# A change to a kernel

A Trainium2 kernel in Tile. Each change is traced through the code before it is run; then its result is given, and at the end why.

## The inputs

From the reference program:

~~~python
D_MODEL = 1024
BATCH = 1
SEQ = 512
DEPTH = 1
DEC_BATCH = 8
DEC_SEQ = 8
PAST_LEN = 1024
PAGE_SIZE = 128
N_DA_HEADS = 4
DA_DK = 64
DA_DV = 128
DA_WIDTH = N_DA_HEADS * DA_DV
QK_WIDTH = N_DA_HEADS * 2 * DA_DK
N_SG_GROUPS = 4
SG_CH = (D_MODEL - DA_WIDTH) // N_SG_GROUPS
SG_WIDTH = N_SG_GROUPS * SG_CH
CHUNK = 128
IN_WIDTH = 2 * QK_WIDTH + DA_WIDTH + 2 * SG_WIDTH
MIX_WIDTH = DA_WIDTH + SG_WIDTH
N_BUCKETS = 32
MAX_DISTANCE = 128
Q_BLOCK = 128
N_EXPERT_GROUPS = 4
EXPERTS_PER_GROUP = 4
N_EXPERTS = N_EXPERT_GROUPS * EXPERTS_PER_GROUP
TOP_K_IN_GROUP = 2
D_EXPERT = 512
N_MOD = 6
EPS = 1e-6
kernel_name = "hymba_diffattn_gmlp_hmoe_step"
_first_inputs = setup_inputs
_narrow_inputs = setup_inputs
~~~

The reference program's inputs, by name, type and shape:

~~~text
x_prompt: float32 [1, 512, 1024]
x_sample: float32 [8, 8, 1024]
c_prompt: float32 [1, 1024]
c_sample: float32 [8, 1024]
cache_k: float32 [80, 1, 128, 4, 128]
cache_v: float32 [80, 1, 128, 4, 128]
page_table: int32 [8, 8]
w_ada: float32 [1, 1024, 6144]
b_ada: float32 [1, 6144]
w_in: float32 [1, 1024, 2560]
w_o: float32 [1, 1024, 1024]
lam_q1: float32 [1, 64]
lam_k1: float32 [1, 64]
lam_q2: float32 [1, 64]
lam_k2: float32 [1, 64]
g_subln: float32 [1, 128]
rel_bias: float32 [32, 4]
g_sg_ln: float32 [1, 4, 128]
b_sg_ln: float32 [1, 4, 128]
w_s: float32 [1, 4, 128, 128]
b_s: float32 [1, 4, 128]
w_rg: float32 [1, 1024, 4]
b_rg: float32 [1, 4]
w_re: float32 [1, 1024, 16]
b_re: float32 [1, 16]
w_gate: float32 [1, 16, 1024, 512]
w_up: float32 [1, 16, 1024, 512]
w_down: float32 [1, 16, 512, 1024]
g_final: float32 [1024]
~~~

## The kernel

This version passes the check below. Parts that the changes do not touch are left out, as marked.

~~~python
import math
from contextlib import ExitStack
import numpy as np
import concourse.bass as bass
import concourse.tile as tile
from concourse import mybir
from concourse._compat import with_exitstack
F32 = mybir.dt.float32
F32R = mybir.dt.float32r
I32 = mybir.dt.int32
AF = mybir.ActivationFunctionType
ALU = mybir.AluOpType
AX = mybir.AxisListType
PSUM = bass.MemoryType.PSUM
DRAM = bass.MemoryType.DRAM
D = 1024
NTOK = 576
EPS = 1e-6
# ... lines 19 to 23 left out
NMID = 6
NSMALL = NMID + 3
NSTAT = 2 * NBIG + NSMALL
NOVER = 24
NJOB = NSTAT + NOVER
AHEAD = 5
FIRST = 5
FB = 2
SPJ = 6
TK = 7.4
# ... lines 34 to 39 stand in the diff
    nf = np.maximum(n, 1).astype(np.float32)
    large = MAX_EXACT + (np.log(nf / np.float32(MAX_EXACT)) / np.float32(np.log(128 / MAX_EXACT))
                         * np.float32(32 - MAX_EXACT)).astype(np.int32)
    large = np.minimum(large, 31)
    return np.where(n < MAX_EXACT, n, large)
class _Cols:
    def __init__(self):
        self.parts = []
        self.at = {}
        self.n = 0
    def add(self, name, a):
        a = np.asarray(a, np.float32)
        full = np.zeros((128, a.shape[1]), np.float32)
        full[:a.shape[0]] = a
        self.at[name] = (self.n, self.n + a.shape[1], a.shape[0])
        self.parts.append(full)
        self.n += a.shape[1]
def _constants():
    c, d = _Cols(), _Cols()
    i = np.arange(128)
    c.add("ident", np.eye(128))
# ... lines 61 to 69 left out
    c.add("iota_r", np.tile(i, (128, 1)))
    c.add("iota_j", np.tile(np.arange(NOVER), (128, 1)))
    row = 128 * np.arange(5)[None] + i[:, None]
    c.add("pair", np.concatenate([row + 1, row + NTOK + 1], 1))
    c.add("trash", i[:, None] + NTOK + 1)
    c.add("tile", np.concatenate([np.tile(i[:, None] // 64, NMID), np.tile(i[:, None] // 32, NSMALL - NMID)], 1))
# ... lines 76 to 99 left out
    return c.at, d.at, np.concatenate(c.parts, 1), np.concatenate(d.parts, 1)
_AT, _AT_START, _CONST, _START = _constants()
@with_exitstack
def step_kernel(ctx, tc, a, dbg=None):
    nc = tc.nc
    (x_prompt, x_sample, c_prompt, c_sample, cache_k, cache_v, page_table, w_ada, b_ada, w_in, w_o,
     lam_q1, lam_k1, lam_q2, lam_k2, g_subln, rel_bias, g_sg_ln, b_sg_ln, w_s, b_s, w_rg, b_rg,
     w_re, b_re, w_gate, w_up, w_down, g_final, consts, start,
     y_prompt, y_sample, nk_prompt, nv_prompt, nk_sample, nv_sample, nsgv_sample) = a
    V, A, G, S = nc.vector, nc.scalar, nc.gpsimd, nc.sync
    keep = tc.keep_in_program_order
    def pool(name, bufs=1, stack=ctx, **kw):
        return stack.enter_context(tc.tile_pool(name=name, bufs=bufs, **kw))
    front, early, decode, first = (ctx.enter_context(ExitStack()) for _ in range(4))
    banks = ctx.enter_context(ExitStack())
    con = pool("con")
    dram = pool("dram", space=DRAM)
    def ring(p, n, tag):
        return lambda name, dt=F32: p.tile([128, n], dt, tag=tag, name=name)
    page = ring(pool("rc", 5), 1024, "c")
    half = ring(pool("rt", 6), 512, "t")
    small_tiles = pool("rs", 4)
    mid = pool("mid")
    pslot = ring(pool("rp", 7, side="right"), 2048, "p")
    wpage = ring(pool("rw", 6, front, side="right"), 1024, "w")
    ph = pool("ph", 1, early, side="right")
    pd = pool("pd", 1, decode)
    kslot = ring(pool("rk", 4, decode), 1024, "k")
    vslot = ring(pool("rv", 3, first), 2048, "v")
    def tiny(shape, name, dt=F32, bufs=4):
        return small_tiles.tile(shape, dt, name=name, bufs=bufs)
    kinds = {}
    def open_banks(**n):
        banks.close()
        kinds.clear()
        for kind, bufs in n.items():
            kinds[kind] = pool("p" + kind, bufs, banks, space=PSUM, reuse_waits="tile")
    def bank(kind, name="bank"):
        kind = kind if kind in kinds else "w"
        return kinds[kind].tile([128, 512], F32, tag=kind, name=name)
    open_banks(acc=4, w=4)
    def rows_of(row, n, parts=128):
        return bass.AP(tensor=row.tensor, offset=row.offset, ap=[[0, parts], [1, n]])
    blob = con.tile([128, _CONST.shape[1]], F32, name="blob")
    startt = vslot("startt")
    def C(name):
        table, at = (startt, _AT_START) if name in _AT_START else (blob, _AT)
        lo, hi, rows = at[name]
        return table[:rows, lo:hi]
    clock, loaded, done, pinned = 0.0, 0.0, {}, False
    def on_pe(op, out, a, *rest, **kw):
        nonlocal clock
        rows, n = out.shape[0], math.prod(out.shape[1:])
        clock += max(n, 32) / 2400 * (1 if a.dtype == F32R else 4 * min(rows, 128) / 128 if rows in (32, 64) else 4 if op is
                                      nc.tensor.matmul else 2)
        ins = op(out, a, *rest, **kw)
        if pinned:
            keep(ins)
# ... lines 158 to 165 left out
    def in_turn(*streams):
        nonlocal clock
        live = [[g, 0.0] for g in streams]
        while live:
            ready = [done.get(s[1], math.inf) if not isinstance(s[1], float) else s[1] for s in live]
            n = next((n for n, t in enumerate(ready) if t <= clock), None)
            if n is None:
# ... lines 173 to 175 left out
            try:
                wait = next(live[n][0])
# ... lines 178 to 180 left out
    crow = page("crow")[:9]
# ... lines 182 to 185 left out
    for t in range(4):
        xin.append(wpage("x"))
        S.dma_start(xin[t], x_prompt[0, t * 128:(t + 1) * 128])
    xs = page("xs")[:64]
    S.dma_start(xs, x_sample.rearrange("b q d -> (b q) d"))
    bias0 = half("bias0").rearrange("p (q f) -> p q f", q=4)
    for g in range(4):
        row = b_ada[0:1, g // 2 * 1024 + g % 2 * 128:]
        A.dma_start(bias0[32 * g:32 * g + 32],
                    bass.AP(tensor=row.tensor, offset=row.offset, ap=[[0, 32], [256, 4], [1, 128]]))
    ident, ones = C("ident"), C("ones")
    mhalf = con.tile([128, 8], F32, name="mhalf")
    G.memset(mhalf, -0.5)
    def rsqrt(src, parts, n, scale):
        t = tiny([128, 8], "rsq")
        V.tensor_scalar(t[:parts, :n], src, scale, EPS, op0=ALU.mult, op1=ALU.add)
        r = tiny([128, 8], "rsr")
        G.tensor_tensor(r[:parts, :n], t[:parts, :n], mhalf[:parts, :n], op=ALU.pow)
        return r[:parts, :n]
    def split(raw, h, l):
        A.copy(h, raw)
        return V.tensor_tensor(l, raw, h, op=ALU.subtract)
    pc = bank("w")
    for k in range(8):
        T.transpose(pc[:, k * 9:(k + 1) * 9], crow[:, k * 128:(k + 1) * 128], ident[:9, :9])
    cT = ph.tile([128, 8, 32], F32, name="cT")
    V.memset(cT, 0.0)
    ce = tiny([128, 72], "ce", bufs=1)
    A.activation(ce, pc[:, :72], AF.Exp, scale=-1.0)
    V.tensor_scalar(ce, ce, 1.0, None, op0=ALU.add)
# ... lines 216 to 226 left out
    def ada_rest(j):
        ws = [w[:, c:c + 1024] for w in (vslot("wada"), vslot("wada")) for c in (0, 1024)]
        ws += [kslot("wada") for _ in range(4)]
        for k in range(8):
            S.dma_start(ws[k], w_ada[0, k * 128:(k + 1) * 128, (j + 2) * 1024:(j + 3) * 1024])
        ms = half("modsb")[:, :256]
        pm = bank("acc")
# ... lines 234 to 237 left out
        if j < 3:
            pt = bank("w")
            for c in range(2):
                T.transpose(pt[:, c * 128:(c + 1) * 128], ms[:, c * 128:(c + 1) * 128], ident)
# ... lines 242 to 245 left out
        row = modd[MOD[nm], 0:1, :]
        S.dma_start(m, bass.AP(tensor=row.tensor, offset=row.offset + 1024, ap=[[1024, 8], [0, 8], [1, 1024]])
                    if sample else rows_of(row, 1024))
        return m
    xT = [vslot("xT"), vslot("xT")]
    for t in range(4):
        sq = page("sq")
        ss = tiny([128, 1], "ss")
        A.activation(sq, xin[t], AF.Square, accum_out=ss)
        V.tensor_scalar(xin[t], xin[t], rsqrt(ss, 128, 1, 1.0 / D), None, op0=ALU.mult)
        for k2 in range(2):
            pb = bank("w")
            for k in range(4):
                T.transpose(pb[:, k * 128:(k + 1) * 128], xin[t][:, (4 * k2 + k) * 128:(4 * k2 + k + 1) * 128], ident)
            (A.copy if k2 else V.tensor_copy)(
                xT[k2].rearrange("p (k t) -> p k t", k=4)[:, :, t * 128:(t + 1) * 128],
                pb.rearrange("p (k t) -> p k t", k=4))
    sq = page("sq")
    ss = tiny([128, 1], "ss")
    A.activation(sq[:64], xs, AF.Square, accum_out=ss[:64])
    V.tensor_scalar(xs, xs, rsqrt(ss[:64], 64, 1, 1.0 / D), None, op0=ALU.mult)
    pxs = bank("w")
    for k in range(8):
        T.transpose(pxs[:, k * 64:(k + 1) * 64], xs[:, k * 128:(k + 1) * 128], ident[:64, :64])
    h1s = half("h1s").rearrange("p (k b q) -> p k b q", k=8, b=8)
# ... lines 271 to 275 left out
    def ada_first(q):
# ... lines 277 to 290 left out
        T.transpose(pt[:, :128], ms, ident)
        pv = pt[:, :128].rearrange("p (j k r) -> p j k r", j=2, k=2)
        ks = slice(2 * q, 2 * q + 2)
# ... lines 294 to 296 left out
    def modulate(q):
        if q % 2 == 0:
            hh.append(pslot("h1h", F32R))
            hl.append(pslot("h1l", F32R))
        ks = slice(2 * q, 2 * q + 2)
        for k in (2 * q, 2 * q + 1):
            xk, oh, ol = (x[k // 4][:, (k % 4) * 512:(k % 4 + 1) * 512] for x in (xT, hh, hl))
            V.tensor_scalar(xk, xk, scT[:, k, 0:1], shT[:, k, 0:1], op0=ALU.mult, op1=ALU.add)
            split(xk, oh, ol)
        h, sh4 = h1s[:, ks], [128, 2, 8, 8]
        G.tensor_tensor(h, h, scT[:, ks, 1:9, None].to_broadcast(sh4), op=ALU.mult)
        G.tensor_tensor(h, h, shT[:, ks, 1:9, None].to_broadcast(sh4), op=ALU.add)
        hv = h.rearrange("p k b q -> p k (b q)")
        A.copy(hs[:, ks, :64], hv)
        G.tensor_tensor(hs[:, ks, 64:], hv, hs[:, ks, :64], op=ALU.subtract)
    def mm3(out, x, w, first, last):
        T.matmul(out, x[0], w[0], start=first, stop=False)
        T.matmul(out, x[0], w[1], start=False, stop=False)
        T.matmul(out, x[1], w[0], start=False, stop=last)
    def mm2(out, x, w, first, last):
        T.matmul(out, x, w[0], start=first, stop=False)
        T.matmul(out, x, w[1], start=False, stop=last)
# ... lines 319 to 321 left out
    G.memset(vsm[0][64:, :], 0.0)
# ... lines 323 to 325 left out
    def load_win(c, k2):
        raw = wpage("win")
# ... lines 328 to 330 left out
    def weight_stream():
        todo = [(load_win, c, k2) for c in (4, 3) for k2 in range(4)] + [(load_wout, j) for j in range(8)]
        raw = [f(*x) for f, *x in todo[:2]]
        for n in range(len(todo)):
            wh, wl = wpage("winh", F32R), wpage("winl", F32R)
            keep(split(raw[n], wh, wl))
            if n + 2 < len(todo):
                f, *x = todo[n + 2]
                raw.append(f(*x))
            yield wh, wl
    def z_steps(c, done, sample, load, ahead=None):
        acc = [bank("acc") for _ in range(4)]
        sb = bank("x")
        def prepare(k2):
            raw = load(c, k2)
            wh, wl = wpage("winh", F32R), wpage("winl", F32R)
            split(raw, wh, wl)
            return wh, wl
        if ahead is None:
            ws = [prepare(0)]
        for k2 in range(4):
            if ahead is not None:
                ws = ahead
                ws.append(next(load))
            elif k2:
                ws.append(prepare(k2))
            w = [[x[:, k * 512:(k + 1) * 512] for x in ws[-2 if ahead is not None else -1]] for k in range(2)]
            for k in (2 * k2, 2 * k2 + 1):
                for t in range(4):
                    cs = slice((k % 4) * 512 + t * 128, (k % 4) * 512 + (t + 1) * 128)
                    mm3(acc[t], (hh[k // 4][:, cs], hl[k // 4][:, cs]), w[k % 2], k == 0, k == 7)
                    if ahead is not None:
# ... lines 363 to 366 left out
        lo = half("zlo")
        A.copy(lo[:64], sb[64:128, :])
        V.tensor_tensor(sample, sb[:64, :], lo[:64], op=ALU.add)
        for t in range(4):
            done(t, acc[t], A.copy if t % 2 else V.tensor_copy)
    def load_head(c, h):
        raw, lo = wpage("win"), c * 512 + h * 128
        S.dma_start(raw.rearrange("p (k f) -> p k f", k=8), w_in[0, :, lo:lo + 128].rearrange("(k p) f -> p k f", p=128))
        return raw
    def z_heads(raw, h, scale, zTs):
        wh, wl = wpage("winh", F32R), wpage("winl", F32R)
        split(raw, wh, wl)
        pz, pzs = bank("acc"), bank("acc")
        for k in range(8):
            cs = slice((k % 4) * 512, (k % 4 + 1) * 512)
            wk = [x[:, k * 128:(k + 1) * 128] for x in (wh, wl)]
            T.matmul(pz, wk[0], hh[k // 4][:, cs], start=(k == 0), stop=False)
            T.matmul(pz, wk[0], hl[k // 4][:, cs], start=False, stop=False)
            T.matmul(pzs[:, :128], wk[0], hs[:, k], start=(k == 0), stop=False)
            T.matmul(pz, wk[1], hh[k // 4][:, cs], start=False, stop=(k == 7))
            T.matmul(pzs[:, :128], wk[1], hs[:, k], start=False, stop=(k == 7))
        z = half("zT")
# ... lines 389 to 392 left out
    def key_rows(h, kT):
        pk = bank("w")
        for t in range(4):
            T.transpose(pk[:, t * 128:(t + 1) * 128], kT[:, t * 128:(t + 1) * 128], ident)
        kn = half("kn")
# ... lines 398 to 400 left out
    def attention_tables():
        lq = half("lq")[:, :256].rearrange("p (j d) -> p j d", j=4)
        for j, src in enumerate((lam_q1, lam_k1, lam_q2, lam_k2)):
            S.dma_start(lq[:, j, :], rows_of(src, 64))
        V.tensor_tensor(lq[:, 0:2, :], lq[:, 0:4:2, :], lq[:, 1:4:2, :], op=ALU.mult)
        ls = tiny([128, 2], "ls", bufs=1)
        V.reduce_sum(ls, lq[:, 0:2, :], axis=AX.X)
        A.activation(ls, ls, AF.Exp)
        V.tensor_tensor(lam, ls[:, 0:1], ls[:, 1:2], op=ALU.subtract)
        V.tensor_scalar(lam, lam, LAM_INIT, None, op0=ALU.add)
        V.tensor_scalar(nlam, lam, -1.0, None, op0=ALU.mult)
        V.scalar_tensor_tensor(cfac, C("map1n"), lam, C("map0"), op0=ALU.mult, op1=ALU.add)
        relb = tiny([33, 4], "relb", bufs=1)
# ... lines 414 to 416 left out
        for j in range(3):
            n = min(512, WLEN - j * 512)
            pbv = bank("w")
            T.matmul(pbv[:4, :n], relb, C("onehot")[:, j * 512:j * 512 + n], start=True, stop=True)
            bv = half("bv")
# ... lines 422 to 424 left out
        hank = page("hank").rearrange("p (h c) -> p h c", h=4)
        S.dma_start(hank, bass.AP(tensor=bwt.tensor, offset=bwt.offset + W0P, ap=[[1, 128], [WLEN, 4], [1, 256]]))
        hd = page("hd")[:32]
        hdn = tiny([32, 8], "hdn", bufs=1)
# ... lines 429 to 437 left out
        for j in range(2):
            pf = bank("w")
            T.matmul(pf, C("flip"), hank[:, 2 * j:2 * j + 2, :], start=True, stop=True)
# ... lines 441 to 473 left out
        G.indirect_dma_start(out=t, out_offset=None, in_=view,
                             in_offset=bass.IndirectOffsetOnAxis(ap=idx, axis=0))
# ... lines 476 to 489 left out
        V.reduce_max(mxn, snew, axis=AX.X)
# ... lines 491 to 574 left out
        before = None
# ... lines 576 to 636 left out
    def lnorm(z, p):
# ... lines 638 to 642 left out
        for g in range(4):
            A.activation(junk[:p], z3[:, g, :], AF.Square, bias=mu[:p, g:g + 1],
                         accum_out=va[:p, g:g + 1])
# ... lines 646 to 696 left out
    x1d = dram.tile([NTOK + 128, 1024], F32, name="x1d")
    x1sd = dram.tile([64, 1024], F32, name="x1sd")
    def rows_at(o):
        return slice(128 * o, min(128 * o + 128, NTOK)), (128 if o < 4 else 64)
# ... lines 701 to 705 left out
        for cs in (slice(0, 512), slice(512, 1024)):
# ... lines 707 to 746 left out
        A.activation(z, pz, AF.Copy, scale=modT[:, 0, j:j + 1])
        V.tensor_tensor(z, z, px, op=ALU.add)
# ... lines 749 to 756 left out
    def second_prompt(k2, xs_, zT, ss, sc2):
        cs = slice(k2 * 512, (k2 + 1) * 512)
# ... lines 759 to 804 left out
    def second_sample(wo, x, g1, sc2, sh2):
# ... lines 806 to 808 left out
        for k in range(4):
            T.transpose(pm[:, k * 64:(k + 1) * 64], mgs[:, k * 128:(k + 1) * 128], ident[:64, :64])
        A.copy(mT[:, :256], pm[:, :256])
        yield 1.0
        yield ("wo", 7)
        pz = bank("w")
        for k in range(8):
            for cc in range(2):
                T.matmul(pz[64 * cc:64 * cc + 64, :], osT[:, k, :] if k < 4 else mT[:, (k - 4) * 64:(k - 3) * 64],
                         wo[k][:, cc * 512:(cc + 1) * 512],
                         start=(k == 0), stop=(k == 7))
        yield 0.6
        hi = half("zhi")
        A.copy(hi[:64], pz[64:128, :])
        for cc, z in enumerate((pz[:64], hi[:64])):
            cs = slice(cc * 512, (cc + 1) * 512)
            tm = half("gm")
            keep(V.tensor_tensor(tm[:64], z, g1[:, cs], op=ALU.mult))
            V.tensor_tensor(x[:64, cs], x[:64, cs], tm[:64], op=ALU.add)
        rows, p = rows_at(4)
        S.dma_start(x1sd, x[:p])
        h2, hp = page("h2"), page("h2p")
        s2 = tiny([128, 1], "ss2")
        A.activation(h2[:p], x[:p], AF.Square, accum_out=s2[:p])
        r = rsqrt(s2[:p], p, 1, 1.0 / D)
# ... lines 834 to 836 left out
        S.dma_start(h2d[rows, :], hp[:p])
        yield 8.5
        hT = h2.rearrange("p (k t) -> p k t", k=8)
        for k2 in range(2):
            pm = bank("w")
            for k in range(4):
                kk = k2 * 4 + k
                T.transpose(pm[:, k * p:(k + 1) * p], hp[:p, kk * 128:(kk + 1) * 128], ident[:p, :p])
            A.copy(hT[:, k2 * 4:k2 * 4 + 4, :p], pm[:, :4 * p].rearrange("p (k t) -> p k t", k=4))
# ... lines 846 to 859 left out
    def route(P, t0, n):
        ts_ = slice(t0, t0 + n)
        lg = L[:P, ts_].rearrange("p t (r e) -> p t r e", e=4)
        def tl(shape, name):
            return tiny([128, 5] + shape, name, bufs=1)[:P, ts_]
        def first_max(v, rows, name):
            b4 = [P, n, rows, 4]
            m, mm, eq = tl([rows], name + "m"), tl([rows], name + "x"), tl([rows, 4], name + "e")
            V.reduce_max(m, v, axis=AX.X)
            V.tensor_tensor(eq, v, m[:, :, :, None].to_broadcast(b4), op=ALU.is_equal)
            V.tensor_tensor(eq, eq, C("pri")[:P, None, None, :].to_broadcast(b4), op=ALU.mult)
            V.reduce_max(mm, eq, axis=AX.X)
            V.tensor_tensor(eq, eq, mm[:, :, :, None].to_broadcast(b4), op=ALU.is_equal)
# ... lines 873 to 884 left out
        V.tensor_tensor(d, lg[:, :, 0, :], m1[:, :, 0:1].to_broadcast([P, n, 4]), op=ALU.subtract)
        A.activation(d, d, AF.Exp)
        gp = tl([], "gp")
        V.reduce_sum(gp, d, axis=AX.X)
        V.reciprocal(gp, gp)
        d2, e2 = tl([4], "rd2"), tl([], "e2")
        V.tensor_tensor(d2, m2, m1[:, :, 1:5], op=ALU.subtract)
        V.tensor_tensor(d2, d2, og, op=ALU.mult)
        V.reduce_sum(e2, d2, axis=AX.X)
        A.activation(e2, e2, AF.Exp)
        rr = tl([], "rr")
        V.tensor_scalar(rr, e2, 1.0, None, op0=ALU.add)
# ... lines 897 to 904 left out
    eidi = [con.tile([128, 16], I32, name="eidi") for _ in range(2)]
# ... lines 906 to 910 left out
    idxt, idxd = ([con.tile([128, n], I32, name=f"{x}{i}") for i, n in enumerate(NCOL)] for x in ("idxt", "idxd"))
    rowf = [con.tile([128, 4, n], F32, name=f"rowf{i}") for i, n in enumerate(NCOL)]
    dup = con.tile([128, 4, NSMALL], F32, name="dup")
    idxs = con.tile([128, NSMALL], I32, name="idxs")
    FAR = 128.0 * NJOB
    def positions():
        pp = bank("x")
        T.matmul(pp[:, :80], C("before"), M.rearrange("p t e -> p (t e)"), start=True, stop=False)
        T.matmul(pp[:, :80], ones, cum[:, 0:5].rearrange("p t e -> p (t e)"), start=False, stop=True)
        T.matmul(pp[:, 80:96], ones, cum[:, 5, :], start=True, stop=True)
        pos = tiny([128, 6, 16], "pos", bufs=2)
        V.tensor_copy(pos, pp[:, :96].rearrange("p (t e) -> p t e", e=16))
        return pos
    def pair_rows(slot, ncol, ring):
        se = tiny([128, 2, 5, 16], "se", bufs=1)
        V.tensor_tensor(se, E, slot[:, None].to_broadcast([128, 2, 5, 16]), op=ALU.mult)
        slots, sjf, srf = (tiny([128, 2, 5], x, bufs=1) for x in ("slots", "sjf", "srf"))
        V.reduce_sum(slots, se, axis=AX.X)
        sj = tiny([128, 2, 5], "sj", I32, bufs=1)
        V.tensor_copy(sj, slots)
        V.tensor_scalar(sj, sj, 7, None, op0=ALU.logical_shift_right)
# ... lines 932 to 936 left out
        eq, op = cols(half("eq")), cols(half("op", F32R))
        V.tensor_tensor(eq, C("iota_j")[:, None, None, :ncol].to_broadcast(b4), sjf[:, :, :, None].to_broadcast(b4),
                        op=ALU.is_equal)
        V.tensor_tensor(op, eq, C("pair").rearrange("p (j t) -> p j t", j=2)[:, :, :, None].to_broadcast(b4),
                        op=ALU.mult)
        orows = []
        for t, k in ((0, 4), (4, 1)):
            orow = ring("orow", F32R).rearrange("p (j t r) -> p j t r", j=2, t=4)[:, :, :k]
            sh = [128, 2, k, 128]
            V.tensor_tensor(orow, C("iota_r")[:, None, None, :].to_broadcast(sh),
                            srf[:, :, t:t + k, None].to_broadcast(sh), op=ALU.is_equal)
# ... lines 948 to 953 left out
        def weights(row):
            ow = half("ow", F32R)[:, :2 * n].rearrange("p (j t s n) -> p j t s n", j=2, t=5, s=2)
            for i, w in enumerate((wth, wtl)):
# ... lines 957 to 963 left out
    def write_lists(pair, i):
        n = NCOL[i]
        pair = pair[:, :n]
        pd1, pd2 = (tiny([128, 24], x, bufs=1)[:, :n] for x in ("pd1", "pd2"))
        V.tensor_scalar(pd1, pair, float(NTOK), -float(NTOK), op0=ALU.is_gt, op1=ALU.mult)
        V.scalar_tensor_tensor(pd1, pair, -1.0, pd1, op0=ALU.add, op1=ALU.add)
        V.tensor_scalar(idxt[i], pd1, 0.0, None, op0=ALU.max)
        V.tensor_scalar(pd2, pair, 0.0, C("trash"), op0=ALU.is_equal, op1=ALU.mult)
# ... lines 972 to 975 left out
    def first_expert():
# ... lines 977 to 979 left out
        V.scalar_tensor_tensor(key, pp[:, :16], 16.0, C("rev_e"), op0=ALU.mult, op1=ALU.add)
        V.reduce_max(most, key, axis=AX.X)
        V.tensor_scalar(key, key, most, None, op0=ALU.is_equal)
        V.scalar_tensor_tensor(prio, key, 32768.0, C("rev_e"), op0=ALU.mult, op1=ALU.add)
        V.tensor_tensor(key, key, C("iota_e"), op=ALU.mult)
        V.reduce_sum(most, key, axis=AX.X)
        V.tensor_copy(eid0, most)
    def order_experts():
        two = tiny([128, 2, 16], "two", bufs=1)
# ... lines 989 to 997 left out
        V.scalar_tensor_tensor(key, count, 16.0, prio, op0=ALU.mult, op1=ALU.add)
        V.tensor_tensor(work16, key[:, None, :].to_broadcast(s16), key[:, :, None].to_broadcast(s16), op=ALU.is_gt)
        V.reduce_sum(rank, work16, axis=AX.X)
        V.tensor_tensor(work16, rank[:, None, :].to_broadcast(s16), C("iota_e")[:, :, None].to_broadcast(s16),
                        op=ALU.is_equal)
        V.tensor_tensor(work16, work16, C("iota_e")[:, None, :].to_broadcast(s16), op=ALU.mult)
        eid = st([128, 16], "eid")
        V.reduce_sum(eid, work16, axis=AX.X)
        V.tensor_copy(eidi[0], eid)
        big, capm = st([128, 16], "big"), st([128, 16], "capm")
        V.tensor_scalar(big, rank, float(NBIG), None, op0=ALU.is_lt)
        V.tensor_scalar(base, rank, float(NBIG), None, op0=ALU.min)
        V.tensor_tensor(base, base, rank, op=ALU.add)
        V.tensor_scalar(base, base, 128.0, None, op0=ALU.mult)
        V.tensor_scalar(cap, rank, float(NBIG + NSMALL), 32.0, op0=ALU.is_lt, op1=ALU.mult)
        V.tensor_scalar(capm, rank, float(NBIG + NMID), 32.0, op0=ALU.is_lt, op1=ALU.mult)
        V.tensor_tensor(cap, cap, capm, op=ALU.add)
        V.scalar_tensor_tensor(cap, big, 192.0, cap, op0=ALU.mult, op1=ALU.add)
        yield 7.5
        slot = tiny([128, 5, 16], "slot", bufs=1)
# ... lines 1018 to 1022 left out
        V.tensor_tensor(wtl, wts, wth, op=ALU.subtract)
# ... lines 1024 to 1027 left out
        for p, lo, hi in ((64, 0, NMID), (32, NMID, NSMALL)):
            for g in range(0, 128, p):
                V.tensor_copy(dup[g:g + p, :, lo:hi], rowf[0][:p, :, 2 * NBIG + lo:2 * NBIG + hi])
            V.scalar_tensor_tensor(idxs[:, lo:hi], dup[:, 3, lo:hi], 128.0 / p, C("tile")[:, lo:hi],
                                   op0=ALU.mult, op1=ALU.add)
    def list_over():
        pos = positions()
        over = st([128, 16], "over")
        V.tensor_tensor(over, pos[:, 5, :], cap, op=ALU.subtract)
        nj, nj1 = st([128, 16], "nj"), st([128, 16], "nj1")
        V.tensor_scalar(nj, over, 0.0, None, op0=ALU.is_gt)
# ... lines 1039 to 1042 left out
        V.tensor_tensor(work16, C("iota_e")[:, None, :].to_broadcast(s16), C("iota_e")[:, :, None].to_broadcast(s16),
# ... lines 1044 to 1046 left out
        V.reduce_sum(ob, work16, axis=AX.X)
        tot = st([128, 1], "tot")
        V.reduce_sum(tot, nj, axis=AX.X)
        V.tensor_copy(toti, tot)
        yield
        slot = tiny([128, 5, 16], "slot", bufs=1)
# ... lines 1053 to 1056 left out
        V.scalar_tensor_tensor(shift, ob, 128.0, cap, op0=ALU.mult, op1=ALU.subtract)
        V.tensor_tensor(slot, slot, shift[:, None, :].to_broadcast(s5), op=ALU.add)
        pair, weights = pair_rows(slot, NOVER, page)
# ... lines 1060 to 1064 left out
        V.tensor_tensor(oe, ob, nj, op=ALU.add)
        s24 = [128, NOVER, 16]
        ge, le2 = (half(x)[:, :NOVER * 16].rearrange("p (a b) -> p a b", a=NOVER) for x in ("ge", "le2"))
        ij = C("iota_j")[:, :NOVER, None].to_broadcast(s24)
# ... lines 1069 to 1071 left out
        V.tensor_tensor(ge, ge, le2, op=ALU.mult)
        V.tensor_tensor(ge, ge, C("iota_e")[:, None, :].to_broadcast(s24), op=ALU.mult)
        oeid = st([128, NOVER], "oeid")
        V.reduce_sum(oeid, ge, axis=AX.X)
        V.scalar_tensor_tensor(idxo, oeid[:, :, None].to_broadcast([128, NOVER, 2]), 256.0,
                               C("pid2")[:, None, :].to_broadcast([128, NOVER, 2]), op0=ALU.mult, op1=ALU.add)
# ... lines 1078 to 1082 left out
    def load_half(r, n):
        slot = {"p": pslot, "v": vslot}[raw_order[len(raws)]]
# ... lines 1085 to 1091 left out
    def load_tokens(j, p):
        xg = page("xg")
        G.indirect_dma_start(out=xg[:p], out_offset=None, in_=h2d[:, :],
                             in_offset=bass.IndirectOffsetOnAxis(ap=idxt[0][:p, j:j + 1], axis=0))
        return xg
    def put(y, idx, parts=1):
        G.indirect_dma_start(out=x1d[:, :].rearrange("n (g c) -> (n g) c", g=parts), out_offset=bass.IndirectOffsetOnAxis(ap=idx, axis=0), in_=y, in_offset=None,
                             compute_op=ALU.add)
    def halves(raw):
        out = []
        for q in range(2):
            h, l = wpage("weh", F32R), wpage("wel", F32R)
            split(raw[:, q * 1024:(q + 1) * 1024], h, l)
            out.append((h, l))
        return out
    def big_job(r, js):
# ... lines 1108 to 1111 left out
        for xg in xgs:
            xh, xl = act1("xh", F32R), act1("xl", F32R)
            for k2 in range(2):
                px = bank("w")
                for k in range(4):
                    kk = 4 * k2 + k
                    T.transpose(px[:, k * 128:(k + 1) * 128], xg[:, kk * 128:(kk + 1) * 128], ident)
                o = slice(k2 * 512, (k2 + 1) * 512)
                split(px, xh[:, o], xl[:, o])
            xs2.append((xh, xl))
        pz = [[], []]
        for j in range(2):
            for hf in range(2):
                yield
                w = halves(raws[r, 2 * j + hf])
                if hf == 0:
                    pz[j] = [bank("acc") for _ in range(n)]
# ... lines 1129 to 1134 left out
        for b in range(n):
            sg, he = half("sg"), half("he")
# ... lines 1137 to 1141 left out
            for k in range(4):
                T.transpose(phh[:, k * 128:(k + 1) * 128], he[:, k * 128:(k + 1) * 128], ident)
            ehl = act0("ehl", F32R)
            split(phh, ehl[:, :512], ehl[:, 512:])
            es.append(ehl)
        for hf in range(2):
            yield
            w = halves(raws[r, 4 + hf])
            if hf == 0:
                py = [[bank("acc"), bank("acc")] for _ in range(n)]
            for k in range(2):
                kk = 2 * hf + k
                for b in range(n):
                    for cc in range(2):
                        mm3(py[b][cc], [es[b][:, o + kk * 128:o + (kk + 1) * 128] for o in (0, 512)],
                            [x[:, cc * 512:(cc + 1) * 512] for x in w[k]], kk == 0, kk == 3)
        ys = [page("y") for _ in range(n)]
        for b in range(n):
# ... lines 1160 to 1164 left out
            for cc in range(2):
                cs = slice(cc * 512, (cc + 1) * 512)
                V.tensor_tensor(ys[b][:, cs], py[b][cc], g2[:, cs], op=ALU.mult)
        yield
        for b in range(n):
            put(ys[b], idxd[0][:, js[b]:js[b] + 1])
        yield
    def small_job(r, j):
        n = j - 2 * NBIG
        p = 64 if n < NMID else 32
        tiles, w, m = 128 // p, 8 * p, 2 * p
# ... lines 1176 to 1178 left out
        for k in range(8):
            T.transpose(px[:, k * p:(k + 1) * p], xg[:p, k * 128:(k + 1) * 128], ident[:p, :p])
        xT = half("xT")
        A.copy(xT[:, :w], px[:, :w])
        for hf in range(2):
            yield
            if hf == 0:
                pz = bank("acc")
            for k in range(4):
                kk = 4 * hf + k
                for g in range(tiles):
                    up, c = divmod(g, tiles // 2)
                    T.matmul(pz[p * g:p * g + p, :w], xT[:, kk * p:(kk + 1) * p],
                             raws[r, 2 * up + hf][:, k * 512 + c * w:k * 512 + (c + 1) * w], start=(kk == 0), stop=(kk == 7))
        sg, he = half("sg"), half("he")
        A.activation(sg[64:128, :w], pz[0:64, :w], AF.Silu)
        V.scalar_tensor_tensor(he[:64, :w].rearrange("t (k f) -> t f k", k=4),
                               pz[64:128, :w].rearrange("t (f k) -> t f k", k=4), dup[64:128, 0, n:n + 1],
                               sg[64:128, :w].rearrange("t (f k) -> t f k", k=4), op0=ALU.mult, op1=ALU.mult)
        phh = bank("w")
        for k in range(4):
            T.transpose(phh[:m, k * 64:(k + 1) * 64], he[:64, k * m:(k + 1) * m], ident[:64, :64])
        eT = half("eT")
        for c in range(128 // m):
            V.tensor_copy(eT[m * c:m * c + m, :4 * p].rearrange("f (k t) -> f k t", k=4),
                          phh[:m, :256].rearrange("f (k c t) -> f c k t", k=4, t=p)[:, c])
        yield
        py = bank("acc")
        for k in range(4):
            for g in range(tiles):
# ... lines 1209 to 1219 stand in the diff
    for q in range(4):
        next(first_steps[q])
        if q < 2:
            wins.append(load_win(2, q))
    first_z = z_steps(2, lambda t, pz, ev: ev(zv[:, t, :], pz), vsm[0][:64], lambda c, k2: wins[k2])
    for q in range(4):
        next(first_steps[q])
        modulate(q)
        if q > 0:
            next(first_z)
            if q < 3:
                wins.append(load_win(2, q + 1))
    zv = pslot("zv").rearrange("p (t f) -> p t f", t=4)
    next(first_z)
    next_heads = [load_head(c, 0) for c in range(2)]
    for _ in first_z:
        pass
    S.dma_start(startt[:, :_START.shape[1]], start)
    G.dma_start(nv_prompt[0, 0].rearrange("(t p) h d -> p t (h d)", p=128), zv)
    for g in range(4):
        row = b_ada[0:1, 2048 + g * 256:]
# ... lines 1241 to 1243 left out
    next(tables)
# ... lines 1245 to 1247 left out
    for h in range(4):
# ... lines 1249 to 1252 left out
        if h == 0:
            next(tables)
            next(tables)
# ... lines 1256 to 1264 left out
        if h == 2:
            ada_rest(3)
            G.memset(qbd, 0.0)
            page_rows()
            decoding = decode_all()
            next(decoding)
    router_prompt()
    first.close()
    vslot = ring(pool("rv", 6, decode), 1024, "v")
# ... lines 1274 to 1276 left out
    def bulk():
        nonlocal late, modt, mods, gf, g2p, g2s, x1s, g2x
# ... lines 1279 to 1281 left out
        ws = [next(weights)]
# ... lines 1283 to 1285 left out
        for n, wait in enumerate(z_steps(3, lambda t, pz, ev: ev(zu[:, t, :], pz), mgs, weights, ws)):
# ... lines 1287 to 1293 left out
        early.close()
        late = ctx.enter_context(ExitStack())
        modt = ring(pool("mx", 5, late, side="right", reuse_waits="tile"), 1024, "m")
        mods = [load_mod(modt(nm), nm, False) for nm in ("sc2", "sh2")]
        x1 = pslot("x1")
        xr.extend(load_x(o, x) for o, x in enumerate((x1[:, :1024], x1[:, 1024:], modt("x1"), modt("x1"))))
        yield from mix_transposed(zu, m)
        zT.extend([pslot("zT"), pslot("zT")])
        for j in range(8):
            if j < 7:
                ws.append(next(weights))
            yield from out_cols(j, ws[8 + j], m, xr, zT)
            if j == SPJ:
                yield from second_prompt(0, xr, zT, ss, mods[0])
        e = [pslot("end") for _ in range(3)]
        gf, g2p, g2s, x1s = e[0][:, :1024], e[0][:, 1024:], e[1][:64, :1024], e[1][:64, 1024:]
        g2x = {2: e[2][:, :512], 4: e[2][:, 512:768]}
        S.dma_start(gf, rows_of(g_final, 1024))
        load_mod(g2p, "g2", False)
        load_mod(g2s, "g2", True)
        S.dma_start(x1s, x1sd)
        for n, x in g2x.items():
            for g in range(n):
                c, p = D // n, 128 // n
                S.dma_start(x[p * g:p * g + p], rows_of(modd[MOD["g2"], 0:1, g * c:(g + 1) * c], c, p))
        done["last"] = clock + 1.4
    def load_wo(k, slot):
        wo.append(slot("wo"))
        S.dma_start(wo[k], w_o[0, k * 128:(k + 1) * 128, :])
        done["wo", k] = arrival(1.46)
    def prompt_chain():
        yield "last"
        half1 = second_prompt(1, xr, zT, ss, mods[0])
        for _ in range(5):
            yield next(half1)
        r = logits_prompt(ss)
        for _ in half1:
            pass
        route(128, 0, 4)
        for o in range(4):
            A.mul(xr[o], xr[o], r[:, o:o + 1])
        for o in range(4):
            norm_prompt(o, xr[o], mods[1])
        yield 8.0
        yield "sampled"
        lists = order_experts()
        wait = next(lists)
        for rn in plan[:HURRY]:
            load_half(*rn)
        yield wait
        for _ in lists:
            pass
    def sample_chain():
        nonlocal vslot, act0
        yield "decoded"
# ... lines 1349 to 1356 stand in the diff
            load_half(0, n)
        done["sampled"] = clock
    big = [(r, (n,)) for r in range(NBIG) for n in range(6)]
    small = [(r, ns) for r in range(NBIG, NBIG + NSMALL) for ns in ((0, 2), (1, 3), (4, 5))]
    plan, used, keys = [], [], {}
    at = len(big) + len(small)
    for i in range(at):
        n = at - LAST
        m = FIRST * 6 // FB
        late_big = (i + 1 - m) * (6 * NBIG - 6) // (n - m) > (i - m) * (6 * NBIG - 6) // (n - m)
        r, ns = (big if (i % FIRST < FB if i < m else i < n and late_big) else small).pop(0)
        keys.setdefault(r, []).append(i)
        new = [(r, n) for n in ns if r > 0 or n >= AHEAD]
# ... lines 1370 to 1378 stand in the diff
        for nm, t_ in (("L", L), ("idxt", idxt[1]), ("idxo", idxo), ("toti", toti)):
            if nm in dbg:
                S.dma_start(dbg[nm], t_)
    events = []
    def add(key, fn):
        events.append((key, len(events), fn))
    def add_job(gen, keys):
        step = lambda: next(gen)
        add(keys[0] - TK, step)
        add(keys[0] - 1.4, step)
        for k in keys:
            add(k, step)
        add(keys[-1] + 1.6, step)
    for q, ks in keys.items():
        add_job(big_job(q, (2 * q, 2 * q + 1)) if q < NBIG else small_job(q, q + NBIG), ks)
    more = list_over()
    for n in range(6):
# ... lines 1396 to 1412 stand in the diff
    with tc.For_i(0, nover, 1) as i:
        io = lp.tile([128, 4], I32, name="io")
        V.tensor_copy(io[:, 0:2], idxo[:, bass.ds(i, 1), :].rearrange("p a h -> p (a h)"))
        V.tensor_copy(io[:, 2:3], idxt[1][:, bass.ds(i, 1)])
        V.tensor_copy(io[:, 3:4], idxd[1][:, bass.ds(i, 1)])
        fo = lp.tile([128, 3], F32, name="fo")
        V.tensor_copy(fo[:, :, None], rowf[1][:, 0:3, bass.ds(i, 1)])
        xg = lp.tile([128, 1024], F32, name="lxg")
        G.indirect_dma_start(out=xg, out_offset=None, in_=h2d[:, :],
                             in_offset=bass.IndirectOffsetOnAxis(ap=io[:, 2:3], axis=0))
        lxT = lp.tile([128, 1024], F32, name="lxT")
        for k2 in range(2):
            px = bank("w")
            for k in range(4):
                kk = 4 * k2 + k
                T.transpose(px[:, k * 128:(k + 1) * 128], xg[:, kk * 128:(kk + 1) * 128], ident)
            A.copy(lxT[:, k2 * 512:(k2 + 1) * 512], px)
        def stream(view, hf):
            return gather(lp.tile([128, 2048], F32, name="lraw", bufs=2), view, io[:, hf:hf + 1])
        pz = []
        for view in (wgv, wuv):
            pz.append(bank("acc"))
# ... lines 1435 to 1440 left out
        sg = lp.tile([128, 512], F32, name="lsg")
# ... lines 1442 to 1446 left out
        for k in range(4):
            T.transpose(pe[:, k * 128:(k + 1) * 128], he[:, k * 128:(k + 1) * 128], ident)
        V.tensor_copy(sg, pe)
        py = [bank("ms"), bank("ms")]
        for hf in range(2):
            raw = stream(wdv, hf)
            for k in range(2):
                kk = 2 * hf + k
                for cc in range(2):
                    T.matmul(py[cc], sg[:, kk * 128:(kk + 1) * 128],
                             raw[:, k * 1024 + cc * 512:k * 1024 + cc * 512 + 512],
                             start=(kk == 0), stop=(kk == 3))
        A.activation(lxT, g2p, AF.Identity, scale=fo[:, 2:3], bias=fo[:, 1:2])
        for cc in range(2):
# ... lines 1461 to 1491 stand in the diff
_OUTS = [((1, 512, 1024), 'float32'), ((8, 8, 1024), 'float32'), ((1, 1, 512, 4, 128), 'float32'),
         ((1, 1, 512, 4, 128), 'float32'), ((8, 1, 8, 4, 128), 'float32'), ((8, 1, 8, 4, 128), 'float32'),
         ((8, 1, 8, 4, 128), 'float32')]
def kernel(**inputs):
    import concourse.bacc as _bacc
    from concourse.bass_utils import run_bass_kernel_spmd as _run
    nc = _bacc.Bacc("TRN2", target_bir_lowering=False, num_devices=1)
    arrays, args = {}, []
    given = [(name, np.ascontiguousarray(inputs[name])) for name in _INS]
    given += [("consts", _CONST), ("start", _START)]
    for name, a in given:
        arrays[f"in_{name}_dram"] = a
        args.append(nc.dram_tensor(f"in_{name}_dram", a.shape, mybir.dt.from_np(a.dtype), kind="ExternalInput").ap())
    for i, (shape, dtype) in enumerate(_OUTS):
        dt = mybir.dt.from_np(np.dtype(dtype))
        args.append(nc.dram_tensor(f"out_{i}_dram", shape, dt, kind="ExternalOutput").ap())
# ... lines 1508 to 1511 left out
~~~

## The check

Each version is built for the chip and then run in the instruction-level simulator with its race detector on. The run must end, and the outputs must be finite and agree with the reference within bounds. A version can fail by a data race, a semaphore race, a deadlock, NaN or inf, wrong values, a read of memory that it has not written, or a refusal by the build. The simulator fills memory that was never written with NaN and refuses most reads of bytes that still belong to an earlier tile. Tile gives a tile its slot at its first write; tiles of one tag take their slots in the order in which the code first writes them, while other ready work may be reordered; a deadlock over slots is found when the kernel is built.

## Change 1, to the kernel above

~~~diff
--- before.py
+++ after.py
@@ -34,6 +34,7 @@
 RING = 'pvpvpvpvv'
 HURRY = 1
 LAST = 6
+NLATE = 2
 MAX_EXACT = 16
 def _bucket(n):
     n = np.maximum(n, 0)
@@ -1209,11 +1210,15 @@
                 T.matmul(py[p * g:p * g + p, :w], eT[:, k * p:(k + 1) * p],
                          raws[r, 4 + k // 2][:, (k % 2) * 1024 + g * w:(k % 2) * 1024 + (g + 1) * w],
                          start=(k == 0), stop=(k == 3))
-        y = half("y")[:, :w]
+        last = n - (NSMALL - NLATE)
+        if last == 0:
+            yl.extend(act0("yl").rearrange("p (n c) -> p n c", c=w)[:, i] for i in range(NLATE))
+        y = yl[last] if last >= 0 else half("y")[:, :w]
         A.activation(y, g2x[tiles], AF.Identity, scale=dup[:, 2, n:n + 1], bias=dup[:, 1, n:n + 1])
         V.tensor_tensor(y, py[:, :w], y, op=ALU.mult)
         yield
-        put(y, idxs[:, n:n + 1], tiles)
+        if last < 0:
+            put(y, idxs[:, n:n + 1], tiles)
         yield
     first_steps = [ada_first(q) for q in range(4)]
     wins = []
@@ -1349,8 +1354,10 @@
         g1, sc2, sh2 = (load_mod(t(nm)[:64], nm, True) for nm, t in (("g1", page), ("sc2", page), ("sh2", modt)))
         yield from second_sample(wo, page("x1s"), g1, sc2, sh2)
         decode.close()
-        vslot = ring(pool("rv", 5, rv), 2048, "v")
+        keep_late = pool("kl", 1, rv)
+        sel.extend(keep_late.tile([128, NTOK], F32, name=f"sel{n}") for n in range(NLATE))
         act0 = ring(pool("ra0", 2, rv, reuse_waits="tile"), 1024, "a")
+        vslot = ring(pool("rv", 5, vslots), 2048, "v")
         route(64, 4, 1)
         first_expert()
         for n in range(AHEAD):
@@ -1370,9 +1377,9 @@
         plan += new
         used += [i] * len(new)
     late = modt = mods = act0 = gf = g2p = g2s = x1s = g2x = None
-    zT, xr, wo, lgT = [], [], [], []
+    zT, xr, wo, lgT, sel = [], [], [], [], []
     ss = tiny([128, 4, 2], "ss2p", bufs=1)
-    rv = ctx.enter_context(ExitStack())
+    rv, vslots = (ctx.enter_context(ExitStack()) for _ in range(2))
     open_banks(acc=4, w=2, s=1, x=1)
     in_turn(sample_chain(), prompt_chain(), decoding, bulk())
     if dbg is not None:
@@ -1396,17 +1403,69 @@
         add(at / 2 + 2 * n, lambda: next(more, None))
     for i, rn in enumerate(plan[HURRY:]):
         add(used[max(i + HURRY - 10, 0)] - 0.3, lambda rn=rn: load_half(*rn))
-    events.sort()
-    events.reverse()
     def until(key):
         while events and events[-1][0] < key:
             events.pop()[2]()
     late.close()
+    yl = []
+    def selection(n):
+        dest = dup[:, 3, NSMALL - NLATE + n:NSMALL - NLATE + n + 1]
+        for o in range(5):
+            t = slice(128 * o, min(128 * o + 128, NTOK))
+            V.tensor_scalar(sel[n][:, t], C("iota_r")[:, :t.stop - t.start], dest, -128.0 * o, op0=ALU.subtract,
+                            op1=ALU.is_equal)
+    for n in range(NLATE):
+        add(at / 3 + n, lambda n=n: selection(n))
+    events.sort()
+    events.reverse()
     open_banks(acc=6, w=2)
     act1 = ring(pool("ra", 4, late, side="right", reuse_waits="tile"), 1024, "a")
     until(1000)
-    late.close()
-    front.close()
+    def late_rows(o, x=None):
+        p, pb = rows_at(o)[1], [bank("acc"), bank("acc")]
+        for n in range(NLATE):
+            for g in range(4):
+                gs = slice(32 * g, 32 * g + 32)
+                T.matmul(pb[g // 2][:p, g % 2 * 256:g % 2 * 256 + 256], sel[n][gs, rows_at(o)[0]], yl[n][gs], start=(n == 0),
+                         stop=(n == NLATE - 1 and x is None))
+        for c in range(2 if x is not None else 0):
+            T.matmul(pb[c][:p], ident[:p, :p], x[:, c * 512:(c + 1) * 512], start=False, stop=True)
+        return pb
+    def out_rows(o):
+        return y_sample.rearrange("b q d -> (b q) d") if o == 4 else y_prompt[0, o * 128:(o + 1) * 128]
+    HALVES = [slice(0, 512), slice(512, 1024)]
+    def finish(o):
+        rows, p = rows_at(o)
+        x, y = wpage("xl")[:p], page("yo")[:p]
+        S.dma_start(x, x1d[rows, :])
+        yield
+        whole = o in (0, 2, 4)
+        for cs, pb in zip(HALVES, late_rows(o, x if whole else None)):
+            if o == 4:
+                V.tensor_tensor(x[:, cs], pb[:p], g2s[:, cs], op=ALU.mult)
+            elif whole:
+                A.copy(x[:, cs], pb)
+            else:
+                V.tensor_tensor(x[:, cs], pb, x[:, cs], op=ALU.add)
+        if o == 4:
+            G.tensor_tensor(x, x, x1s, op=ALU.add)
+        s3 = tiny([128, 1], "s3", bufs=5)
+        A.activation(y, x, AF.Square, accum_out=s3[:p])
+        yield
+        r = rsqrt(s3[:p], p, 1, 1.0 / D)
+        yield
+        keep(V.scalar_tensor_tensor(y, x, r, gf[:p], op0=ALU.mult, op1=ALU.mult))
+        S.dma_start(out_rows(o), y)
+        yield
+    tiles = [finish(o) for o in (4, 0, 1, 2, 3)]
+    for g in tiles:
+        next(g)
+    for n in range(7):
+        for i, g in enumerate(tiles):
+            if 0 <= n - i < 3:
+                next(g)
+    for s in (vslots, late, front):
+        s.close()
     open_banks(acc=2, w=2, ms=2)
     lp = ctx.enter_context(tc.tile_pool(name="loop", bufs=1, reuse_waits="tile"))
     nover = nc.values_load(toti[0:1, 0:1], min_val=0, max_val=NOVER)
@@ -1461,31 +1520,21 @@
             cs = slice(cc * 512, (cc + 1) * 512)
             V.tensor_tensor(lxT[:, cs], py[cc], lxT[:, cs], op=ALU.mult)
         put(lxT, io[:, 3:4])
-    def finish(o):
-        rows, p = rows_at(o)
-        xy = vslot("xy")[:p]
-        x, y = xy[:, :1024], xy[:, 1024:]
-        S.dma_start(x, x1d[rows, :])
-        yield
-        if o == 4:
-            V.tensor_tensor(x, x, g2s, op=ALU.mult)
-            V.tensor_tensor(x, x, x1s, op=ALU.add)
-        s3 = tiny([128, 1], "s3", bufs=5)
-        A.activation(y, x, AF.Square, accum_out=s3[:p])
-        yield
-        r = rsqrt(s3[:p], p, 1, 1.0 / D)
-        yield
-        keep(V.scalar_tensor_tensor(y, x, r, gf[:p], op0=ALU.mult, op1=ALU.mult))
-        S.dma_start(y_sample.rearrange("b q d -> (b q) d") if o == 4 else y_prompt[0, o * 128:(o + 1) * 128], y)
-        yield
-    tiles = [finish(o) for o in (4, 0, 1, 2, 3)]
-    for g in tiles:
-        next(g)
-    tiles = [tiles[o] for o in (1, 2, 0, 3, 4)]
-    for n in range(7):
-        for i, g in enumerate(tiles):
-            if 0 <= n - i < 3:
-                next(g)
+        for o in range(5):
+            rows, p = rows_at(o)
+            x, y = (lp.tile([128, 1024], F32, name=n)[:p] for n in ("lx", "ly"))
+            S.dma_start(x, x1d[rows, :])
+            for cs, pb in zip(HALVES, late_rows(o)):
+                V.tensor_tensor(x[:, cs], pb[:p], x[:, cs], op=ALU.add)
+            if o == 4:
+                V.tensor_tensor(x, x, g2s, op=ALU.mult)
+                V.tensor_tensor(x, x, x1s, op=ALU.add)
+            s3, r = (lp.tile([128, 1], F32, name=n)[:p] for n in ("ls3", "lr"))
+            A.activation(y, x, AF.Square, accum_out=s3)
+            V.tensor_scalar(s3, s3, 1.0 / D, EPS, op0=ALU.mult, op1=ALU.add)
+            G.tensor_tensor(r, s3, mhalf[:p, :1], op=ALU.pow)
+            V.scalar_tensor_tensor(y, x, r, gf[:p], op0=ALU.mult, op1=ALU.mult)
+            S.dma_start(out_rows(o), y)
 _INS = ['x_prompt', 'x_sample', 'c_prompt', 'c_sample', 'cache_k', 'cache_v', 'page_table', 'w_ada', 'b_ada',
         'w_in', 'w_o', 'lam_q1', 'lam_k1', 'lam_q2', 'lam_k2', 'g_subln', 'rel_bias', 'g_sg_ln', 'b_sg_ln',
         'w_s', 'b_s', 'w_rg', 'b_rg', 'w_re', 'b_re', 'w_gate', 'w_up', 'w_down', 'g_final']
~~~

### Trace

1. The diff, hunk by hunk.
- `NLATE = 2` is added.
- `small_job`: the last two jobs write `y` into `yl`, two views of one `act0("yl")` tile (tag "a"), and skip `put`.
- `sample_chain`: new pool "kl" with `sel0`, `sel1` ([128, 576] fp32); `vslot` moves to the new stack `vslots`.
- `sel`, `rv`, `vslots` are declared.
- `selection` events are added and the sort moves down. New `late_rows` uses two "acc" PSUM banks per call. `finish` moves ahead of the loop, with `x` from `wpage` and `y` from `page`. `vslots`, `late`, `front` close afterwards.
- The loop body recomputes all five output tiles after `put`, with `lx`, `ly`, `ls3`, `lr`.

2. Are names defined before use? NSMALL = 9, so `last = n - 7`: n = 7 gives 0, n = 8 gives 1. Both have n ≥ NMID, so p = 32, tiles = 4, w = 256. `act0("yl")` is [128, 1024], viewed as 4 × 256; i = 0, 1 take columns 0:256 and 256:512. `yl = []` runs before `until(1000)` steps any job. Job 7's keys precede job 8's because `small` is popped in order, so `yl` is filled when `yl[1]` is read. `sel` is filled inside `in_turn`, before the events run.

3. Does `yl` starve tag "a"? The ring has 2 slots, and `yl` holds one until the loop ends. `big_job` keeps `es` with one `ehl` per block, two for `(2 * q, 2 * q + 1)`. The condition `i < n and late_big` with n = at − 6 makes the last six plan entries small: jobs 7 and 8, three keys each. The last big key is at most at − 7. `ehl` is allocated two steps before that job's final matmuls, so by key at − 7. `yl` is allocated in job 7's step at key at − 4, and no `ehl` follows it. The printed use of tag "a" fits.

4. Is `selection` right? It computes `(iota_r − dest) == −128·o`, so `sel[n][p, 128·o + j]` is 1 where dest = 128·o + j. For o = 4 the slice is 512:576, 64 columns, inside [128, 576]. Five slices write all 576 columns. `dest = dup[:, 3, 7 + n]` is written by the `dup[g:g + p, :, lo:hi]` copies in `order_experts`, which finish inside `in_turn`. Trash rows, `i + NTOK + 1` ≥ 577, match no column. The operands are SBUF on VectorE with one pointer scalar and one immediate, which is legal.

5. Space. `sel` adds 2 × 576 × 4 = 4608 B per partition, `lx` and `ly` add 8 KiB in the loop, where the five `vslot` slots (40 KiB) are now released. Several pool sizes are in lines left out, so the total cannot be formed. PSUM: `acc=6, w=2` is 8 banks; the loop has `acc=2`, and `late_rows` takes two at a time after `pz` is consumed.

6. `late_rows` by hand, for o = 4 (first in `tiles`, p = 64, `x` given). The output is `pb[g // 2][:p, g % 2 * 256 : +256]`; operands are `sel[n][gs, ...]` and `yl[n][gs]` with `gs = 32g : 32g + 32`.
- n = 0, g = 0: bank pb0, columns 0:256, operand partitions 0:32, start=True.
- n = 0, g = 1: bank pb0, columns 256:512, partitions 32:64, start=True.
- n = 0, g = 2: pb1, 0:256, partitions 64:96, start=True.
- n = 0, g = 3: pb1, 256:512, partitions 96:128, start=True.
- n = 1, g = 0..3: the same places, start=False.
- c = 0, 1: `ident[:p, :p]` times `x`, whole bank, start=False.

7. Do the written-bits survive? The Trainium skill, "PSUM — Partial Sum Buffer", states that a first matmul clears the bits of the whole 2 KiB bank on the quadrants it writes, and that a later matmul without the flag overwrites where the bit is clear. Matmul (0, 1) writes the same partitions `[:p]` of pb0 as (0, 0), so it clears the bits of columns 0:256. Matmul (1, 0) then overwrites job 7's contribution there. Likewise (0, 3) clears pb1 0:256 and (1, 2) overwrites. Columns 0:256 and 512:768 of each row lose job 7's output whenever that expert holds tokens. The earlier `small_job` groups `pz[p * g:p * g + p]` differ: each lies in its own quadrants. Here nothing separates the groups. This fault yields finite wrong values, seen at the final comparison unless a tool stops on it sooner.

8. Do these matmuls collide in a bank? The Trainium skill, "TensorE: Matmul & The Clock Gate", states that the row tile follows the operands' start partition, and that K = 32 matmuls in distinct row groups run concurrently, starting a few ns apart. So g = 0 is row tile 0 and g = 1 is row tile 32, issued back to back, both writing pb0 on partitions 0:64. The PSUM page adds that different row tiles may not access one bank at the same time, that software must synchronise them, and that this raises the collision error at four or more fp32 columns; each writes 256. Tile gives two TensorE instructions queue order only, which does not cover different row tiles; one PSUM tile per row tile would be safe. No line between (0, 0) and (0, 1) waits: they read the same `sel[0]`, `yl[0]` tiles and write disjoint columns. The pair (0, 2), (0, 3) repeats this on pb1. This is an unordered PSUM bank conflict, at the second matmul of the first `late_rows` call.

9. The remaining places.
- `S.dma_start(x, x1d[rows, :])` follows all `put` calls by Tile's dependency on the `x1d` tile.
- Five `wpage("xl")` tiles fit a ring of 6. `page("yo")` has five in a ring of 5, first written in staggered order and released by the output DMA; other long-lived `page` tiles would lie in lines left out.
- For whole tiles the identity matmul reads `x` before `x[:, cs]` is rewritten, a tracked write-after-read.
- `V.tensor_tensor(x, pb[:p], g2s)` has one PSUM input; `G.tensor_tensor(x, x, x1s)` is all SBUF.
- The loop rewrites `out_rows(o)` each trip after the earlier store; `late_rows(o)` there carries the faults of steps 7 and 8 again.

10. Weighing. Step 7 corrupts values on every schedule. Step 8 arises one matmul earlier than the first overwrite needs, in the first `late_rows` call, and depends on no data: `finish` is outside the dynamic loop. The forecast is a PSUM bank conflict between row tiles reported first. If the detector or the builder orders those matmuls, the fault of step 7 remains. A pass is unlikely.

Verdict before the run: it fails with a data race (chance of passing: 4 in 100).

### Result

The version failed with a data race.

~~~text
PsumBankConflict: PSUM bank conflict (core 0): PE WRITE(bank_6823) and the earlier PE WRITE(bank_6823) both use PSUM bank 5, partitions 0-31, and nothing orders them: the earlier instruction is PE instruction #3297 and engine PE is only synchronized with PE instructions through #3280. PSUM collision: two Tensor Engine matmuls from different row tiles (stationary operands at SBUF partitions 0 and 32, tiling mode 32x64) write the same PSUM bank quadrant (partitions 0-63 and 0-63) without ordering. The PE array runs different row tiles of one tiling mode concurrently; on trn2 this is NRT error 1004 (PSUM_COLLISION) at 4 or more fp32 columns per matmul and silently wrong sums at 1-2 columns.
Prior Instruction I-6825 :  PE Matmult out=[dt.float32@bank_6823_set:[[512, 64], [1, 256]]] in=[dt.float32@yl_6740_set:[[1024, 32], [1, 256]], dt.float32@sel0_4410_set+512:[[576, 32], [1, 64]]] start_tensor_calc=True stop_tensor_calc=False tile_size=(32, 64) tile_position=(0, 0) 
Current Instruction I-6826 :  PE Matmult out=[dt.float32@bank_6823_set+256:[[512, 64], [1, 256]]] in=[dt.float32@yl_6740_set+32768:[[1024, 32], [1, 256]], dt.float32@sel0_4410_set+18944:[[576, 32], [1, 64]]] start_tensor_calc=True stop_tensor_calc=False tile_size=(32, 64) tile_position=(32, 0) 
~~~

## Trying a fix

Step 8 found this fault: I-6825 and I-6826 are its matmuls g = 0 and g = 1, row tiles 0 and 32, unordered in bank 5. Step 7's cleared bits share that loop. Block-diagonal `yl` tiles under 128-row contractions cure both, keeping two banks per call.

~~~diff
--- before.py
+++ after.py
@@ -1213,8 +1213,13 @@
         last = n - (NSMALL - NLATE)
         if last == 0:
-            yl.extend(act0("yl").rearrange("p (n c) -> p n c", c=w)[:, i] for i in range(NLATE))
-        y = yl[last] if last >= 0 else half("y")[:, :w]
+            yl.extend(act0("yl") for _ in range(NLATE))
+            for t in yl:
+                G.memset(t, 0.0)
+        y = half("y")[:, :w]
         A.activation(y, g2x[tiles], AF.Identity, scale=dup[:, 2, n:n + 1], bias=dup[:, 1, n:n + 1])
         V.tensor_tensor(y, py[:, :w], y, op=ALU.mult)
+        if last >= 0:
+            for g in range(tiles):
+                V.tensor_copy(yl[last][p * g:p * g + p, g * w:(g + 1) * w], y[p * g:p * g + p])
         yield
         if last < 0:
@@ -1425,7 +1430,6 @@
         p, pb = rows_at(o)[1], [bank("acc"), bank("acc")]
         for n in range(NLATE):
-            for g in range(4):
-                gs = slice(32 * g, 32 * g + 32)
-                T.matmul(pb[g // 2][:p, g % 2 * 256:g % 2 * 256 + 256], sel[n][gs, rows_at(o)[0]], yl[n][gs], start=(n == 0),
+            for c in range(2):
+                T.matmul(pb[c][:p], sel[n][:, rows_at(o)[0]], yl[n][:, c * 512:(c + 1) * 512], start=(n == 0),
                          stop=(n == NLATE - 1 and x is None))
         for c in range(2 if x is not None else 0):
~~~

Every matmul of `late_rows` now starts at partition 0, and each bank gets one whole-bank start, so neither the conflict nor the bit clearing remains. Zeros outside the blocks keep the sums right. The two `yl` tiles fill both slots of tag "a", after the last `ehl` by the printed keys. Left-out users of that ring, the mixed 128-row and 64-row contractions at `o = 4`, and untested loop stores and space keep some doubt. Chance of passing: 74 in 100.

The patched version passed the check.

The pass confirms that the patched program builds and ends with right values; it was not run on a chip. The patch cures the conflict and the bit clearing: each matmul of `late_rows` starts at partition 0, with one `start=True` per bank. It gives up the compact `yl`, holding both slots of tag "a" through the loop, and adds memsets and block copies. The printed lines show no other place to mend. The build settles the forecast's doubt about slots and space.

## Why change 1 failed

The rule that decides is the Trainium skill's, "PSUM — Partial Sum Buffer": different row tiles of one tiling mode must not write one bank quadrant unordered. Tile gives two TensorE instructions queue order only, which does not order different row tiles. At 256 columns that page gives error 1004, so a chip would meet the fault too (not run). Before the change these jobs went out through `put`, and the matmuls of `small_job` contract all 128 partitions, so they share one row tile, and their groups lie in separate output partitions.

The trace in hindsight. Step 8 decided it. One count in step 10 is false: in the order of step 6 the conflict is at the second matmul and the first overwrite, (1, 0), is the fifth, so it comes three matmuls earlier and not one; the forecast does not depend on it. Step 4 quotes the trash constant rather than the row: `pd1` is -1 where `pair` is 0, so the rows probably start at 576 (the sum is in left-out lines), which still matches no column. The doubt of step 10, whether detector or builder would order the pair, is settled: neither did. Step 7's overwrite of columns 0:256 and 512:768 follows from the skill page but was not shown by a run, as the check stopped first; the patched version has one `start=True` per bank and lacks it. Steps 3, 5 and 9 rested partly on left-out lines: the value of `NBIG`, the `ehl` timing, pool sizes, other `page` tiles. The build of the failing version, which reached the simulator, settles slots and space for it.

To carry over. When new matmuls slice their operands at partitions 0, 32, 64, 96, list bank and output partitions for each: two row tiles that write one bank quadrant with nothing ordering them can collide, even on disjoint columns. In the same table count the `start=True` flags per bank quadrant that fall inside an open accumulation.
